# A change to a kernel

A Trainium2 kernel in Tile. Each change is traced through the code before it is run; then its result is given, and at the end why.

## The inputs

From the reference program:

~~~python
D_MODEL = 1024
BATCH = 1
SEQ = 512
DEPTH = 1
HEAD_DIM = 64
SSD_HEADS = 16
SSD_GROUPS = 2
SSD_STATE = 128
SSD_CONV = 4
SSD_CHUNK = 128
SSD_WIDTH = SSD_HEADS * HEAD_DIM
SSD_BC_WIDTH = SSD_GROUPS * SSD_STATE
SSD_XBC_WIDTH = SSD_WIDTH + 2 * SSD_BC_WIDTH
FOX_HEADS = 16
FOX_WIDTH = FOX_HEADS * HEAD_DIM
Q_BLOCK = 128
MIX_WIDTH = SSD_WIDTH + FOX_WIDTH
D_FF = 2816
FFN_CONV = 3
NORM_EPS = 1e-6
Z_END = SSD_WIDTH
XBC_END = Z_END + SSD_XBC_WIDTH
DT_END = XBC_END + SSD_HEADS
Q_END = DT_END + FOX_WIDTH
K_END = Q_END + FOX_WIDTH
V_END = K_END + FOX_WIDTH
IN_COLS = V_END + FOX_HEADS
kernel_name = 'hybrid_ssd_fox_convffn_layer'
_drawn_inputs = setup_inputs
def setup_inputs(seed: int = 0) -> dict:
    key = jax.random.key(seed)
    ks = jax.random.split(key, 20)
    L = DEPTH
    def nrm(k, shape, scale):
        return jax.random.normal(k, shape, jnp.float32) * scale
    def gain(k, n):
        return 1.0 + 0.02 * jax.random.normal(k, (L, n), jnp.float32)
    dt = jnp.exp(jax.random.uniform(ks[5], (L, SSD_HEADS), jnp.float32, math.log(1e-3), math.log(1e-1)))
    dt_bias = dt + jnp.log(-jnp.expm1(-dt))
    return {
        'x': nrm(ks[0], (BATCH, SEQ, D_MODEL), 1.0),
        'norm_mix_w': gain(ks[1], D_MODEL),
        'w_in': nrm(ks[2], (L, D_MODEL, IN_COLS), D_MODEL ** -0.5),
        'ssd_conv_w': nrm(ks[3], (L, SSD_CONV, SSD_XBC_WIDTH), SSD_CONV ** -0.5),
        'ssd_conv_b': nrm(ks[4], (L, SSD_XBC_WIDTH), 0.02),
        'ssd_dt_bias': dt_bias,
        'ssd_a_log': jnp.log(jax.random.uniform(ks[6], (L, SSD_HEADS), jnp.float32, 1.0, 16.0)),
        'ssd_d': 1.0 + 0.1 * jax.random.normal(ks[7], (L, SSD_HEADS), jnp.float32),
        'ssd_norm_w': gain(ks[8], SSD_WIDTH),
        'fox_f_bias': jax.random.uniform(ks[9], (L, FOX_HEADS), jnp.float32, 2.0, 5.0),
        'fox_q_norm_w': gain(ks[10], HEAD_DIM),
        'fox_k_norm_w': gain(ks[11], HEAD_DIM),
        'w_out': nrm(ks[12], (L, MIX_WIDTH, D_MODEL), MIX_WIDTH ** -0.5),
        'norm_ffn_w': gain(ks[13], D_MODEL),
        'w_up': nrm(ks[14], (L, D_MODEL, 2 * D_FF), D_MODEL ** -0.5),
        'ffn_conv_w': nrm(ks[15], (L, FFN_CONV, 2 * D_FF), FFN_CONV ** -0.5),
        'ffn_conv_b': nrm(ks[16], (L, 2 * D_FF), 0.02),
        'w_down': nrm(ks[17], (L, D_FF, D_MODEL), D_FF ** -0.5),
    }
def setup_inputs(seed=0):
    import zlib
    import numpy as np
    out = dict(_drawn_inputs(seed))
    spreads = {}
    factors = {'norm_mix_w': 2.676,
     'ssd_conv_b': 3.407,
     'ssd_norm_w': 4.867,
     'fox_q_norm_w': 8.0,
     'fox_k_norm_w': 8.0,
     'norm_ffn_w': 4.27,
     'ffn_conv_b': 4.466,
     'ssd_d': 22.612}
    for name, (base, spread) in spreads.items():
        noise = np.random.default_rng([zlib.crc32(name.encode()), seed]).standard_normal(out[name].shape)
        drawn = base * np.exp(spread * noise) if base else spread * noise
        out[name] = jnp.asarray(drawn.astype(out[name].dtype))
    for name, factor in factors.items():
        out[name] = (out[name] * factor).astype(out[name].dtype)
    return out
~~~

## The kernel

This version passes the check below.

~~~python
from contextlib import ExitStack
import concourse.bass as bass
import concourse.tile as tile
from concourse import mybir
from concourse._compat import with_exitstack
from concourse.masks import make_identity
F32 = mybir.dt.float32
F32R = mybir.dt.float32r
AF = mybir.ActivationFunctionType
ALU = mybir.AluOpType
AX = mybir.AxisListType
PSUM = bass.MemoryType.PSUM
P = 128
SEQ = 512
D = 1024
NK = D // P
NTB = SEQ // P
EPS = 1e-6
NEG = -1e30
SSD_HEADS = 16
GROUPS = 2
HPG = SSD_HEADS // GROUPS
FOX_GROUPS = 4
FOX_HPG = 4
HD = 64
D_FF = 2816
NFF = D_FF // P
AHEAD = 2000
WARM = 8
ACT_SQ = (1, 3, 5, 7)
LOW_PART = {
    "feat": "pddddddddp",
    "o0": "dp",
    "o2": "dp",
    "o4": "pd",
    "o5": "pd",
    "o7": "pd",
    "qk1": "dppd",
    "qk2": "pppd",
    "qk3": "dddd",
    "v0": "dd",
    "v1": "pd",
    "v2": "pd",
    "v3": "dd",
    "z1": "pdpd",
}
C_MIX, C_SCW, C_SCB, C_FCW, C_FCB, C_QW, C_KW, C_END = 0, 8, 56, 68, 200, 244, 245, 246
@with_exitstack
def tile_hybrid_layer(
    ctx: ExitStack,
    tc: tile.TileContext,
    x: bass.AP,
    xT: bass.AP,
    wdtf: bass.AP,
    wz: bass.AP,
    wxbc: bass.AP,
    wqkv: bass.AP,
    wout: bass.AP,
    wup: bass.AP,
    wdown: bass.AP,
    pcol: bass.AP,
    norm_ffn_w: bass.AP,
    pdtf: bass.AP,
    ftri: bass.AP,
    ssd_norm_w: bass.AP,
    ssd_d: bass.AP,
    out: bass.AP,
):
    nc = tc.nc
    act, dve, pool, pe = nc.scalar, nc.vector, nc.gpsimd, nc.tensor
    cp = ctx.enter_context(tc.tile_pool(name="cp", bufs=1))
    wp = ctx.enter_context(tc.tile_pool(name="wp", bufs=2))
    pg = ctx.enter_context(tc.tile_pool(name="pg", bufs=3, space=PSUM))
    pm = ctx.enter_context(tc.tile_pool(name="pm", bufs=4, space=PSUM))
    po = ctx.enter_context(tc.tile_pool(name="po", bufs=1, space=PSUM))
    dp = ctx.enter_context(tc.tile_pool(name="dp", bufs=1, space=bass.MemoryType.DRAM))
    cs_d = dp.tile([P, P], F32, tag="cs_d", name="cs_d")
    cf_d = dp.tile([16, NTB, P], F32, tag="cf_d", name="cf_d")
    def raw(ap):
        return ap.bitcast(F32)
    taken = {}
    def low_part(key):
        order = LOW_PART.get(key, "p")
        n = taken.get(key, 0)
        taken[key] = n + 1
        return dve if order[n % len(order)] == "d" else pool
    def load_split(src, sub=None):
        r = wp.tile([P, 1024], F32, tag="wraw", name="wraw", bufs=5)
        nc.sync.dma_start(r, src)
        h = wp.tile([P, 1024], F32R, tag="wh", name="wh")
        l = wp.tile([P, 1024], F32R, tag="wl", name="wl")
        act.copy(h, r)
        (sub or dve).tensor_tensor(out=l, in0=r, in1=raw(h), op=ALU.subtract)
        return h, l
    def mm3(o, ah, al, bh, bl, start, stop, grouped=True):
        kw = {} if grouped else {"skip_group_check": True}
        pe.matmul(o, ah, bh, start=start, stop=False, **kw)
        pe.matmul(o, ah, bl, start=False, stop=False, **kw)
        pe.matmul(o, al, bh, start=False, stop=stop, **kw)
    def bank(name="g"):
        return pg.tile([P, 512], F32, tag="g", name=name)
    def mbank(name="m"):
        return pm.tile([P, 512], F32, tag="m", name=name)
    def rsqrt(dst, src, scale, shape):
        dve.tensor_scalar(out=dst, in0=src, scalar1=scale, scalar2=EPS, op0=ALU.mult, op1=ALU.add)
        pool.tensor_tensor(out=dst, in0=dst, in1=mhalf[:, 0 : shape], op=ALU.pow)
    pc = cp.tile([P, C_END], F32, tag="pc", name="pc")
    ident = cp.tile([P, P], F32, tag="ident", name="ident")
    make_identity(nc, ident)
    ones = cp.tile([P, P], F32, tag="ones", name="ones")
    dve.memset(ones, 1.0)
    mhalf = cp.tile([P, 16], F32, tag="mhalf", name="mhalf")
    dve.memset(mhalf, -0.5)
    warm = cp.tile([P, 16], F32, tag="warm", name="warm")
    act.copy(warm, mhalf)
    x2 = cp.tile([P, NTB, D], F32, tag="x2", name="x2")
    def token_scale(rr, bc, ss, diag_pool):
        rsqrt(rr, ss, 1.0 / D, NTB)
        dg = diag_pool.tile([P, NTB, P], F32, tag="diag", name="diag", bufs=1)
        dve.tensor_mul(
            dg, ident[:, None, :].broadcast_to([P, NTB, P]), rr[:, :, None].broadcast_to([P, NTB, P])
        )
        ps = mbank("rbc")
        pe.matmul(ps, ones, dg.rearrange("p a b -> p (a b)"), start=True, stop=True)
        act.copy(bc, ps)
    pxt = ctx.enter_context(tc.tile_pool(name="pxt", bufs=1))
    actx = ExitStack()
    pa = actx.enter_context(tc.tile_pool(name="pa", bufs=1))
    xh = pxt.tile([P, NK, SEQ], F32R, tag="xh", name="xh")
    xl = pxt.tile([P, NK, SEQ], F32R, tag="xl", name="xl")
    R = pa.tile([P, SEQ], F32, tag="R", name="R")
    r = cp.tile([P, NTB], F32, tag="r", name="r")
    rhalf = cp.tile([P, NTB], F32, tag="rhalf", name="rhalf")
    dsk = pa.tile([P, SSD_HEADS], F32, tag="dsk", name="dsk")
    tokS = pa.tile([P, 2, NTB, 32], F32, tag="tokS", name="tokS")
    nacs = pa.tile([P, NTB, SSD_HEADS], F32, tag="nacs", name="nacs")
    eacs = pa.tile([P, NTB, SSD_HEADS], F32, tag="eacs", name="eacs")
    px_ctx = ExitStack()
    px = px_ctx.enter_context(tc.tile_pool(name="px", bufs=1))
    first = [wp.tile([P, 1024], F32R, tag=t, name=t) for t in ("wh", "wl")]
    wdt = px.tile([P, NK, 64], F32R, tag="wdt", name="wdt")
    def load_x(k):
        xr = px.tile([P, SEQ], F32, tag="xr", name="xr", bufs=NK)
        nc.sync.dma_start(xr, xT[k])
        return xr
    def load_first(half):
        c = slice(half * 512, (half + 1) * 512)
        w = px.tile([P, 512], F32, tag="wr", name="wr", bufs=2)
        nc.sync.dma_start(w, wxbc[8][:, c])
        return c, w
    def split_first(c, w):
        act.copy(first[0][:, c], w)
        dve.tensor_tensor(out=first[1][:, c], in0=w, in1=raw(first[0][:, c]), op=ALU.subtract)
    def split_x(k, xr):
        w = pc[:, C_MIX + k : C_MIX + k + 1]
        act.activation(xh[:, k, :], xr, AF.Copy, scale=w)
        dve.scalar_tensor_tensor(
            out=xl[:, k, :], in0=xr, scalar=w, in1=raw(xh[:, k, :]), op0=ALU.mult, op1=ALU.subtract
        )
    def load_dt():
        w = px.tile([P, NK, 32], F32, tag="wdr", name="wdr")
        nc.sync.dma_start(w.rearrange("p k m -> p (k m)"), wdtf)
        act.copy(wdt[:, :, 0:32], w)
        pool.tensor_tensor(out=wdt[:, :, 32:64], in0=w, in1=raw(wdt[:, :, 0:32]), op=ALU.subtract)
    pdt, b0, spin = bank(), bank(), bank()
    for _ in range(WARM):
        pe.matmul(spin[:, :P], ones, ones, start=True, stop=True)
    load_dt()
    sqs = []
    for k in range(NK):
        xr = load_x(k)
        if k == 0:
            nc.sync.dma_start(pc[:, 0:NK], pcol[:, 0:NK])
        split_x(k, xr)
        sq = px.tile([P, SEQ], F32, tag="sq", name="sq", bufs=NK)
        if k in ACT_SQ:
            act.activation(sq, xr, AF.Square)
        else:
            pool.tensor_tensor(out=sq, in0=xr, in1=xr, op=ALU.mult)
        sqs.append(sq)
        if k in (1, 3):
            split_first(*load_first(k // 2))
    for k in range(NK):
        pe.matmul(pdt[:64, :], wdt[:, k, :], xh[:, k, :], start=k == 0, stop=False, skip_group_check=True)
        pe.matmul(pdt[:32, :], wdt[:, k, 0:32], xl[:, k, :], start=False, stop=k == NK - 1, skip_group_check=True)
        c = slice(k * P, (k + 1) * P)
        mm3(b0, first[0][:, c], first[1][:, c], xh[:, k, :], xl[:, k, :], k == 0, k == NK - 1)
    nc.sync.dma_start(pc[:, NK:], pcol[:, NK:])
    qw8 = cp.tile([P, 1], F32, tag="qw8", name="qw8")
    dve.tensor_scalar(out=qw8, in0=pc[:, C_QW : C_QW + 1], scalar1=HD**-0.5, scalar2=None, op0=ALU.mult)
    kw = pc[:, C_KW : C_KW + 1]
    half_w = cp.tile([P, C_FCW], F32, tag="half_w", name="half_w")
    dve.tensor_scalar(out=half_w, in0=pc[:, 0:C_FCW], scalar1=0.5, scalar2=None, op0=ALU.mult)
    def feature_tile(src, o=None):
        h, l = src if isinstance(src, tuple) else load_split(src, sub=low_part("feat"))
        o = bank() if o is None else o
        for k in range(NK):
            mm3(
                o, h[:, k * P : (k + 1) * P], l[:, k * P : (k + 1) * P], xh[:, k, :], xl[:, k, :],
                k == 0, k == NK - 1,
            )
        return o
    second = load_split(wxbc[10], sub=low_part("second"))
    for k in range(1, NK):
        dve.tensor_add(sqs[0], sqs[0], sqs[k])
    with tc.high_priority(AHEAD):
        for tb in range(NTB):
            pe.matmul(spin[:, tb : tb + 1], sqs[0][:, tb * P : (tb + 1) * P], ones[:, 0:1], start=True, stop=True)
        token_scale(r, R, spin[:, 0:NTB], px)
    dve.tensor_scalar(out=rhalf, in0=r, scalar1=0.5, scalar2=None, op0=ALU.mult)
    px_ctx.close()
    def out_proj(pairs, m, halves=(0, 1)):
        for half in halves:
            ws = [load_split(wout[pair, half], sub=low_part("o%d" % pairs[0])) for pair in pairs]
            for tb in range(NTB):
                s = slice(tb * P, (tb + 1) * P)
                o = bank("po")
                for n, (h, l) in enumerate(ws):
                    for j in range(2):
                        k = 2 * n + j
                        c = slice(j * 512, (j + 1) * 512)
                        mm3(o, m[k][0][:, s], m[k][1][:, s], h[:, c], l[:, c], k == 0, k == 2 * len(pairs) - 1)
                dst = x2[:, tb, half * 512 : (half + 1) * 512]
                dve.tensor_add(dst, o, dst)
    pss_ctx = ExitStack()
    pss = pss_ctx.enter_context(tc.tile_pool(name="pss", bufs=1, reuse_waits="tile"))
    def tmp(tag, name):
        return pss.tile([P, 512], F32, tag=tag, name=name, bufs=4 if tag == "t" else 2)
    def dt_f():
        v = cp.tile([P, 3], F32, tag="v", name="v")
        nc.sync.dma_start(v, pdtf)
        carry = pss.tile([P, P], F32, tag="yt", name="carry", bufs=2)
        nc.sync.dma_start(carry, ftri)
        sgn = v[:, 0:1]
        sb = cp.tile([P, 1], F32, tag="sb", name="sb")
        dve.tensor_mul(sb, sgn, v[:, 1:2])
        mv = cp.tile([P, 1], F32, tag="mv", name="mv")
        act.activation(mv, v[:, 2:3], AF.Exp)
        dve.tensor_scalar(out=mv, in0=mv, scalar1=-1.0, scalar2=None, op0=ALU.mult)
        def pdtile(name):
            tags = {"u": "y", "e": "y", "den": "state", "q": "yt", "ser": "xdt", "ad": "state", "cs": "xdt"}
            return tmp(tags[name], name)[:, :P]
        u = pdtile("u")
        e = pdtile("e")
        for c in range(NTB):
            s, rows = slice(c * P, (c + 1) * P), slice(c * 32, (c + 1) * 32)
            act.copy(u[rows], pdt[32:64, s])
            dve.tensor_add(u[rows], pdt[0:32, s], u[rows])
            dve.tensor_mul(u[rows], u[rows], R[rows, s])
        dve.tensor_scalar(out=u, in0=u, scalar1=sgn, scalar2=sb, op0=ALU.mult, op1=ALU.add)
        dve.scalar_tensor_tensor(out=e, in0=u, scalar=-1.0, in1=u, op0=ALU.mult, op1=ALU.min)
        act.activation(e, e, AF.Exp)
        den = pdtile("den")
        dve.tensor_scalar(out=den, in0=e, scalar1=2.0, scalar2=None, op0=ALU.add)
        dve.reciprocal(den, den)
        dve.tensor_mul(e, e, den)
        q = pdtile("q")
        dve.tensor_mul(q, e, e)
        ser = pdtile("ser")
        dve.tensor_scalar(out=ser, in0=q, scalar1=1.0 / 17, scalar2=None, op0=ALU.mult)
        for n in (15, 13, 11, 9, 7, 5, 3):
            dve.scalar_tensor_tensor(out=ser, in0=ser, scalar=1.0 / n, in1=q, op0=ALU.add, op1=ALU.mult)
        dve.scalar_tensor_tensor(out=ser, in0=ser, scalar=1.0, in1=e, op0=ALU.add, op1=ALU.mult)
        dve.tensor_scalar(out=u, in0=u, scalar1=0.0, scalar2=None, op0=ALU.max)
        dve.scalar_tensor_tensor(out=ser, in0=ser, scalar=2.0, in1=u, op0=ALU.mult, op1=ALU.add)
        ad = pdtile("ad")
        dve.tensor_scalar(out=ad, in0=ser, scalar1=mv, scalar2=None, op0=ALU.mult)
        cs = pdtile("cs")
        dve.tensor_tensor_scan(out=cs, data0=ones, data1=ad, initial=0.0, op0=ALU.mult, op1=ALU.add)
        pt = mbank("pt")
        pe.matmul(pt[:, 256:257], carry, cs[:, P - 1 : P], start=True, stop=True)
        dve.tensor_scalar(out=cs, in0=cs, scalar1=pt[:, 256:257], scalar2=None, op0=ALU.add)
        nc.sync.dma_start(cs_d, cs)
        for c in range(NTB):
            nc.sync.dma_start(cf_d[:, c, :], cs[c * 32 + 16 : (c + 1) * 32, :])
        for j, t in enumerate((ser, cs)):
            pe.transpose(pt[:, j * P : (j + 1) * P], t, ident)
        dve.tensor_copy(tokS.rearrange("p a b c -> p (a b c)"), pt[:, 0:256])
        dve.tensor_scalar(out=nacs, in0=tokS[:, 1, :, 0:16], scalar1=-1.0, scalar2=None, op0=ALU.mult)
        act.activation(eacs, tokS[:, 1, :, 0:16], AF.Exp)
        nc.sync.dma_start(dsk, ssd_d[0:1, :].to_broadcast([P, SSD_HEADS]))
    def token_block(src, key="tb"):
        tiles = [bank("pq") for _ in range(2)]
        for kh in range(2):
            h, l = load_split(src[kh], sub=low_part(key))
            for b in range(2):
                for j in range(4):
                    k = 4 * kh + j
                    for c in range(2):
                        tb = 2 * b + c
                        s = slice(tb * P, (tb + 1) * P)
                        mm3(
                            tiles[b][:, c * 256 : (c + 1) * 256], xh[:, k, s], xl[:, k, s],
                            h[:, j * 256 : (j + 1) * 256], l[:, j * 256 : (j + 1) * 256],
                            k == 0 and c == 0, k == NK - 1, grouped=False,
                        )
        return tiles
    def ssd_proj(g):
        x_tok = [pss.tile([P, 512], F32, tag="x_tok", name="x_tok", bufs=7) for _ in range(NTB)]
        bT = pss.tile([P, SEQ], F32, tag="bT", name="bT", bufs=2)
        cT = pss.tile([P, SEQ], F32, tag="cT", name="cT", bufs=2)
        b_tok = pss.tile([P, NTB, P], F32, tag="b_tok", name="b_tok", bufs=2)
        gz = [pss.tile([P, 512], F32, tag="gz", name="gz", bufs=6) for _ in range(NTB)]
        for j in [8 + g, 10 + g] + list(range(4 * g, 4 * g + 4)):
            o = early.pop(j, None) or feature_tile(wxbc[j])
            xp = tmp("t", "xp")
            dve.tensor_mul(xp, o, R)
            dst = bT if j in (8, 9) else cT if j > 9 else tmp("t", "xs")
            cw = C_SCW + 4 * j
            act.activation(
                dst, xp, AF.Identity, scale=half_w[:, cw + 3 : cw + 4], bias=half_w[:, C_SCB + j : C_SCB + j + 1]
            )
            for s in range(1, 4):
                dve.scalar_tensor_tensor(
                    out=dst[:, s:], in0=xp[:, : SEQ - s], scalar=half_w[:, cw + 3 - s : cw + 4 - s], in1=dst[:, s:],
                    op0=ALU.mult, op1=ALU.add,
                )
            act.activation(xp, dst, AF.Tanh)
            dve.scalar_tensor_tensor(out=dst, in0=xp, scalar=1.0, in1=dst, op0=ALU.add, op1=ALU.mult)
            if j < 10:
                t = po.tile([P, 512], F32, tag="o", name="xT")
                for c in range(NTB):
                    pe.transpose(t[:, c * P : (c + 1) * P], dst[:, c * P : (c + 1) * P], ident)
                tv = t.rearrange("p (c f) -> p c f", c=NTB)
                if j < 8:
                    jj = j - 4 * g
                    for c in range(NTB):
                        act.copy(x_tok[c][:, jj * P : (jj + 1) * P], tv[:, c, :])
                else:
                    act.copy(b_tok, tv)
        for half in range(2):
            tiles = token_block(wz[2 * g + half], "z%d" % g)
            for tb in range(NTB):
                o = tiles[tb // 2][:, (tb % 2) * 256 : (tb % 2 + 1) * 256]
                dst = gz[tb][:, half * 256 : (half + 1) * 256]
                th = pss.tile([P, 256], F32, tag="th", name="th", bufs=2)
                act.activation(dst, o, AF.Copy, scale=rhalf[:, tb : tb + 1])
                act.activation(th, o, AF.Tanh, scale=rhalf[:, tb : tb + 1])
                dve.scalar_tensor_tensor(out=dst, in0=th, scalar=1.0, in1=dst, op0=ALU.add, op1=ALU.mult)
        return x_tok, bT, cT, b_tok, gz
    def heads(ap):
        return ap.rearrange("p (h d) -> p h d", h=HPG)
    def per_head(ap):
        return ap[:, :, None].broadcast_to([P, HPG, HD])
    def ssd_scan(g, x_tok, bT, cT, b_tok, gz):
        mh = pa.tile([P, 4, SEQ], F32R, tag="msh", name="msh")
        ml = pa.tile([P, 4, SEQ], F32R, tag="msl", name="msl")
        hs = slice(g * HPG, (g + 1) * HPG)
        nwb = pss.tile([P, 512], F32, tag="nwb", name="nwb", bufs=1)
        nc.sync.dma_start(nwb, ssd_norm_w[0:1, g * 512 : (g + 1) * 512].to_broadcast([P, 512]))
        state = None
        for c in range(NTB):
            s = slice(c * P, (c + 1) * P)
            sc = pss.tile([P, HPG, P], F32, tag="sc", name="sc", bufs=2)
            nc.sync.dma_start(sc, cs_d[None, c * 32 + g * HPG : c * 32 + (g + 1) * HPG, :].to_broadcast([P, HPG, P]))
            last = sc[:, :, P - 1]
            xdt = pss.tile([P, 512], F32, tag="xdt", name="xdt", bufs=2)
            pool.tensor_tensor(out=heads(xdt), in0=heads(x_tok[c]), in1=per_head(tokS[:, 0, c, hs]), op=ALU.mult)
            if c < NTB - 1:
                dte = pss.tile([P, 2, HPG], F32, tag="dte", name="dte", bufs=2)
                dve.tensor_sub(dte[:, 0, :], last, tokS[:, 1, c, hs])
                dve.tensor_copy(dte[:, 1, :], last)
                act.activation(dte, dte, AF.Exp)
            pool.affine_select(
                out=sc, in_=sc, pattern=[[0, HPG], [1, P]], compare_op=ALU.is_ge, fill=NEG, base=0,
                channel_multiplier=-1,
            )
            for h in range(HPG):
                act.activation(sc[:, h, :], sc[:, h, :], AF.Exp, bias=nacs[:, c, g * HPG + h : g * HPG + h + 1])
            cb = mbank("cb")
            pe.matmul(cb[:, :P], bT[:, s], cT[:, s], start=True, stop=True)
            dve.tensor_mul(sc, sc, cb[:, None, :P].broadcast_to([P, HPG, P]))
            yd = mbank("yd")
            for h in range(HPG):
                pe.matmul(yd[:, h * HD : (h + 1) * HD], sc[:, h, :], xdt[:, h * HD : (h + 1) * HD], start=True, stop=True)
            y = tmp("y", "y")
            pool.tensor_tensor(out=heads(y), in0=heads(x_tok[c]), in1=per_head(dsk[:, hs]), op=ALU.mult)
            dve.tensor_add(y, yd, y)
            if c > 0:
                yo = mbank("yo")
                pe.matmul(yo, cT[:, s], state, start=True, stop=True)
                t = tmp("yt", "yt")
                dve.tensor_mul(heads(t), heads(yo), per_head(eacs[:, c, hs]))
                dve.tensor_add(y, y, t)
            if c < NTB - 1:
                dve.tensor_mul(heads(xdt), heads(xdt), per_head(dte[:, 0, :]))
                st = mbank("st")
                pe.matmul(st, b_tok[:, c, :], xdt, start=True, stop=True)
                new = pss.tile([P, 512], F32, tag="state", name="state", bufs=2)
                if state is None:
                    dve.tensor_copy(new, st)
                else:
                    pool.tensor_tensor(out=heads(new), in0=heads(state), in1=per_head(dte[:, 1, :]), op=ALU.mult)
                    dve.tensor_add(new, st, new)
                state = new
            dve.tensor_mul(y, y, gz[c])
            ss = pss.tile([P, 1], F32, tag="ss", name="ss", bufs=2)
            t = tmp("yt", "yt")
            act.activation(t, y, AF.Square, accum_out=ss)
            rsqrt(ss, ss, 1.0 / 512, 1)
            dve.scalar_tensor_tensor(
                out=y, in0=y, scalar=ss, in1=nwb, op0=ALU.mult, op1=ALU.mult
            )
            tp = mbank("yT")
            for j in range(4):
                pe.transpose(tp[:, j * P : (j + 1) * P], y[:, j * P : (j + 1) * P], ident)
            tv = tp.rearrange("p (j f) -> p j f", j=4)
            act.copy(mh[:, :, s], tv)
            dve.tensor_sub(ml[:, :, s], tv, raw(mh[:, :, s]))
        return [(mh[:, j, :], ml[:, j, :]) for j in range(4)]
    pq_ctx = ExitStack()
    def qk_proj(gi, t):
        tiles = token_block(wqkv[gi, t], "qk%d" % gi)
        tok = pa.tile([P, NTB, 256], F32, tag="tok", name="tok", bufs=4)
        ms = pa.tile([P, 16], F32, tag="ms", name="ms", bufs=2)
        for tb in range(NTB):
            o = tiles[tb // 2][:, (tb % 2) * 256 : (tb % 2 + 1) * 256]
            act.activation(tok[:, tb, :], o, AF.Copy, scale=r[:, tb : tb + 1])
            sq = pa.tile([P, 256], F32, tag="sq", name="sq", bufs=2)
            act.activation(sq, o, AF.Square, scale=r[:, tb : tb + 1])
            dve.tensor_reduce(
                out=ms[:, tb * 4 : tb * 4 + 4], in_=sq.rearrange("p (a b) -> p a b", b=HD), op=ALU.add, axis=AX.X
            )
        rsqrt(ms, ms, 1.0 / HD, 16)
        tv = tok.rearrange("p t (h d) -> p (t h) d", d=HD)
        dve.tensor_mul(tv, tv, ms[:, :, None].broadcast_to([P, 16, HD]))
        return tok
    def v_proj(gi):
        tiles = token_block(wqkv[gi, 2], "v%d" % gi)
        v = [pa.tile([P, NTB, 2, 2 * HD], F32R, tag="v", name="v", bufs=4) for _ in range(2)]
        for pr in range(2):
            for tb in range(NTB):
                c = (tb % 2) * 256 + pr * P
                o = tiles[tb // 2][:, c : c + P].rearrange("p (h d) -> p h d", d=HD)
                act.activation(v[pr][:, tb, :, 0:HD], o, AF.Copy, scale=r[:, tb : tb + 1])
                dve.scalar_tensor_tensor(
                    out=v[pr][:, tb, :, HD:], in0=o, scalar=r[:, tb : tb + 1], in1=raw(v[pr][:, tb, :, 0:HD]),
                    op0=ALU.mult, op1=ALU.subtract,
                )
        return v
    LO, HI = slice(0, HD), slice(HD, P)
    HALVES = ((LO, HI), (HI, LO))
    QOFF = (0, 128, 384, 768)
    def fox_qk(pair, tq, tk):
        qs = [pf.tile([P, SEQ], F32R, tag="qs", name="qs", bufs=4) for _ in range(2)]
        ks = [pf.tile([P, 2, SEQ], F32R, tag="ks", name="ks", bufs=4) for _ in range(2)]
        pr = pair % 2
        for tok, w in ((tk, kw), (tq, qw8)):
            t = mbank("qkT")
            for tb in range(NTB):
                pe.transpose(t[:, tb * P : (tb + 1) * P], tok[:, tb, pr * P : (pr + 1) * P], ident)
            for hd, (own, other) in enumerate(HALVES):
                src, sw = t[own, :], w[own]
                if tok is tq:
                    h, l = qs[hd][own, :], qs[hd][other, :]
                else:
                    h, l = ks[hd][own, 0, :], ks[hd][own, 1, :]
                act.activation(h, src, AF.Copy, scale=sw)
                dve.scalar_tensor_tensor(out=l, in0=src, scalar=sw, in1=raw(h), op0=ALU.mult, op1=ALU.subtract)
                if tok is tk:
                    nc.sync.dma_start(raw(ks[hd][other, :, :]), raw(ks[hd][own, :, :]))
        osum = pf.tile([P, SEQ], F32, tag="osum", name="osum", bufs=2)
        return qs, ks, osum
    def fox_probs(head, qs, ks):
        cum = pf.tile([P, SEQ], F32, tag="cum", name="cum", bufs=2)
        nc.sync.dma_start(
            cum, cf_d.rearrange("h c t -> h (c t)")[head : head + 1, :].to_broadcast([P, SEQ])
        )
        nm = pf.tile([P, NTB], F32, tag="nm", name="nm", bufs=2)
        sm = pf.tile([P, NTB], F32, tag="sm", name="sm", bufs=2)
        bias = pf.tile([P, 1280], F32, tag="bias", name="bias", bufs=2)
        prob = pf.tile([P, 1280], F32, tag="prob", name="prob", bufs=2)
        for qb in range(NTB):
            n = (qb + 1) * P
            b = bias[:, QOFF[qb] : QOFF[qb] + n]
            edge = tokS[:, 1, qb, 16 + head : 17 + head]
            if qb == 0:
                act.activation(b, cum[:, :n], AF.Identity, scale=-1.0, bias=edge)
            else:
                (dve if qb == 2 else pool).tensor_scalar(
                    out=b, in0=cum[:, :n], scalar1=-1.0, scalar2=edge, op0=ALU.mult, op1=ALU.add
                )
            pool.affine_select(
                out=b[:, n - P :], in_=b[:, n - P :], pattern=[[-1, P]], compare_op=ALU.is_ge, fill=NEG, base=0,
                channel_multiplier=1,
            )
        for qb in range(NTB):
            n = (qb + 1) * P
            b = bias[:, QOFF[qb] : QOFF[qb] + n]
            p = prob[:, QOFF[qb] : QOFF[qb] + n]
            sps = mbank("S")
            qst = qs[:, qb * P : (qb + 1) * P]
            pe.matmul(sps[:, :n], qst, ks[:, 0, :n], start=True, stop=False)
            pe.matmul(sps[:, :n], qst, ks[:, 1, :n], start=False, stop=True)
            dve.tensor_tensor_reduce(
                out=p, in0=sps[:, :n], in1=b, scale=-1.0, scalar=-NEG, op0=ALU.add, op1=ALU.min,
                accum_out=nm[:, qb : qb + 1],
            )
            act.activation(p, p, AF.Exp, scale=-1.0, bias=nm[:, qb : qb + 1], accum_out=sm[:, qb : qb + 1])
        dve.reciprocal(sm, sm)
        for qb in range(NTB):
            p = prob[:, QOFF[qb] : QOFF[qb] + (qb + 1) * P]
            dve.tensor_scalar(out=p, in0=p, scalar1=sm[:, qb : qb + 1], scalar2=None, op0=ALU.mult)
        return prob
    def fox_values(head, prob, v, osum):
        lh = head % 2
        own, other = HALVES[head % 2]
        where = {}
        for n, kbs in enumerate(((0,), (1, 3), (2,))):
            w = sum(SEQ - kb * P for kb in kbs)
            t = mbank("pT")
            ph = pf.tile([P, w], F32R, tag="ph%d" % n, name="ph", bufs=2 if n == 0 else 1)
            pl = pf.tile([P, w], F32R, tag="pl%d" % n, name="pl", bufs=2 if n == 0 else 1)
            w = 0
            for kb in kbs:
                where[kb] = (ph, pl, w)
                for qb in range(kb, NTB):
                    o = QOFF[qb] + kb * P
                    pe.transpose(t[:, w : w + P], prob[:, o : o + P], ident)
                    w += P
            act.copy(ph, t[:, :w])
            dve.tensor_sub(pl, t[:, :w], raw(ph))
        o = po.tile([P, 512], F32, tag="o", name="o")
        for kb in range(NTB):
            ph, pl, w = where[kb]
            s = slice(w, w + SEQ - kb * P)
            cols = o[:, kb * P :]
            if kb < NTB - 1:
                passes = ((P, slice(0, P), ph), (HD, slice(0, HD), pl))
            else:
                passes = ((HD, slice(0, HD), ph), (HD, slice(HD, P), ph), (HD, slice(0, HD), pl))
            for n, (m, vc, pt) in enumerate(passes):
                pe.matmul(
                    cols[:m], v[:, kb, lh, vc], pt[:, s], start=kb == 0 and n == 0, stop=kb == NTB - 1,
                    skip_group_check=True,
                )
        act.copy(osum[own, :], o[other, :])
        dve.tensor_add(osum[own, :], o[own, :], osum[own, :])
        if head % 2 == 0:
            return None
        mh = pf.tile([P, SEQ], F32R, tag="mfh", name="mfh", bufs=2)
        ml = pf.tile([P, SEQ], F32R, tag="mfl", name="mfl", bufs=2)
        act.copy(mh, osum)
        dve.tensor_sub(ml, osum, raw(mh))
        return mh, ml
    def urgent():
        return tc.high_priority(AHEAD)
    early = {8: b0, 10: feature_tile(second), 0: feature_tile(wxbc[0], po.tile([P, 512], F32, tag="o", name="j0"))}
    dt_f()
    st0 = ssd_proj(0)
    with urgent():
        m0 = ssd_scan(0, *st0)
    for tb in range(NTB):
        nc.sync.dma_start(x2[:, tb, :], x[tb * P : (tb + 1) * P, :])
    st1 = ssd_proj(1)
    for pair in range(2):
        out_proj((pair,), m0[2 * pair : 2 * pair + 2])
    with urgent():
        m1 = ssd_scan(1, *st1)
    qk, vs = {}, {}
    def project(g):
        qk[g] = [qk_proj(g, 0), qk_proj(g, 1)]
    def project_v(g):
        vs[g] = v_proj(g)
    project(0)
    project_v(0)
    pss_ctx.close()
    pf_ctx = ExitStack()
    pf = pf_ctx.enter_context(tc.tile_pool(name="pf", bufs=1, reuse_waits="tile"))
    pairs, probs, mf = {}, {}, []
    def start_pair(p):
        with urgent():
            pairs[p] = fox_qk(p, *qk[p // 2])
    def start_head(n):
        qs, ks, _ = pairs[n // 2]
        with urgent():
            probs[n] = fox_probs(n, qs[n % 2], ks[n % 2])
    def end_head(n):
        with urgent():
            m = fox_values(n, probs.pop(n), vs[n // 4][n % 4 // 2], pairs[n // 2][2])
        if m is not None:
            mf.append(m)
    fillers = {0: ["q1"], 3: ["v1"], 4: ["q2", "v2"], 5: ["o0"], 8: ["q3"], 9: ["a", "o1"], 10: ["v3"], 12: ["o2"], 15: ["b"]}
    def fill(name):
        if name == "a":
            out_proj((2,), m1[0:2])
        elif name == "b":
            out_proj((3,), m1[2:4])
        elif name[0] == "q":
            project(int(name[1:]))
        elif name[0] == "v":
            project_v(int(name[1:]))
        else:
            g = int(name[1:])
            out_proj((4 + g,), mf[2 * g : 2 * g + 2])
    start_pair(0)
    start_head(0)
    start_head(1)
    for n in range(16):
        for f in fillers.get(n, ()):
            fill(f)
        if n % 2 == 0 and n < 14:
            start_pair(n // 2 + 1)
        end_head(n)
        if n + 2 < 16:
            start_head(n + 2)
    out_proj((7,), mf[6:8])
    hh = pxt.tile([P, NK, SEQ], F32R, tag="xh", name="hh")
    hl = pxt.tile([P, NK, SEQ], F32R, tag="xl", name="hl")
    nw = pa.tile([P, D], F32, tag="tok", name="nw", bufs=4)
    nc.sync.dma_start(nw, norm_ffn_w.to_broadcast([P, D]))
    for half in range(2):
        c = slice(half * 512, (half + 1) * 512)
        ks = slice(half * 4, half * 4 + 4)
        for tb in range(NTB):
            s = slice(tb * P, (tb + 1) * P)
            with urgent():
                xw = pa.tile([P, 512], F32, tag="tok", name="xw", bufs=4)
                (dve if (half, tb) == (1, 3) else pool).tensor_tensor(out=xw, in0=x2[:, tb, c], in1=nw[:, c], op=ALU.mult)
                t = mbank("hT")
                for j in range(4):
                    pe.transpose(t[:, j * P : (j + 1) * P], xw[:, j * P : (j + 1) * P], ident)
                tv = t.rearrange("p (j f) -> p j f", j=4)
                act.copy(hh[:, ks, s], tv)
                dve.tensor_sub(hl[:, ks, s], tv, raw(hh[:, ks, s]))
    pf_ctx.close()
    actx.close()
    pb = ctx.enter_context(tc.tile_pool(name="pb", bufs=1, reuse_waits="tile"))
    NH = NFF // 2
    HT = SEQ // 2
    N1, N2 = slice(0, 512), slice(512, 1024)
    def operand(slot=None):
        if slot is None:
            hl_ = [pb.tile([P, NH, HT], F32R, tag=t, name=t, bufs=2) for t in ("oh", "ol")]
            return hl_[0], hl_[1]
        pair_ = [pxt.tile([P, NK, SEQ], F32R, tag=t, name="o" + t) for t in ("xh", "xl")]
        return tuple(
            t.rearrange("p a b -> p (a b)")[:, 0 : NH * HT].rearrange("p (a b) -> p a b", b=HT) for t in pair_
        )
    a11, a12 = operand(), operand()
    a22 = pb.tile([P, NH, HT], F32, tag="a22", name="a22")
    S1, S2, S3, S4 = [pb.tile([P, NH, HT], F32, tag="S%d" % n, name="sum%d" % n) for n in (1, 2, 3, 4)]
    r2 = pb.tile([P, NTB], F32, tag="r2", name="r2")
    ss = pb.tile([P, NTB], F32, tag="ss", name="ss")
    UNITS = [(k, min(k + 2, NH)) for k in range(0, NH, 2)]
    B11, B12, B21, B22 = 0, 1, 2, 3
    def part(q, u):
        return wdown[q, :, UNITS[u][0] * 512 : UNITS[u][1] * 512]
    def load_unit(q, u):
        rw = wp.tile([P, 1024], F32, tag="wraw", name="wraw", bufs=5)
        nc.sync.dma_start(rw[:, 0 : (UNITS[u][1] - UNITS[u][0]) * 512], part(q, u))
        return rw
    turn = [0]
    def split_unit(u, src):
        n = (UNITS[u][1] - UNITS[u][0]) * 512
        where = pb if turn[0] % 3 == 2 else wp
        turn[0] += 1
        h = where.tile([P, 1024], F32R, tag="wh", name="wh")
        l = where.tile([P, 1024], F32R, tag="wl", name="wl")
        act.copy(h[:, :n], src[:, :n])
        dve.tensor_tensor(out=l[:, :n], in0=src[:, :n], in1=raw(h[:, :n]), op=ALU.subtract)
        return h, l
    pu_ctx = ExitStack()
    pu = pu_ctx.enter_context(tc.tile_pool(name="pu", bufs=1, reuse_waits="tile"))
    R2 = pu.tile([P, SEQ], F32, tag="R2", name="R2")
    def up_proj(fs, cuts):
        ws = [load_split(wup[f]) for f in fs]
        os = [bank("up") for _ in fs]
        w = SEQ // cuts
        for cut in range(cuts):
            s = slice(cut * w, (cut + 1) * w)
            for o, (h, l) in zip(os, ws):
                for k in range(NK):
                    ks = slice(k * P, (k + 1) * P)
                    mm3(
                        o[:, s], h[:, ks], l[:, ks], hh[:, k, s], hl[:, k, s], k == 0 and cut == 0, k == NK - 1,
                        grouped=cuts == 1,
                    )
        return os
    early = up_proj((0, NFF), 2)
    for tb in range(NTB):
        junk = pu.tile([P, D], F32, tag="junk", name="junk", bufs=2)
        act.activation(junk, x2[:, tb, :], AF.Square, accum_out=ss[:, tb : tb + 1])
    token_scale(r2, R2, ss, pu)
    def split_into(o, src, lo, hi):
        act.copy(o[0][:, lo:hi, :], src[:, lo:hi, :])
        dve.tensor_sub(o[1][:, lo:hi, :], src[:, lo:hi, :], raw(o[0][:, lo:hi, :]))
    def gated(j):
        both = []
        for part in range(2):
            f = part * NFF + j
            o = early[part] if j == 0 else up_proj((f,), 1)[0]
            xp = pu.tile([P, SEQ], F32, tag="up", name="up", bufs=3)
            dve.tensor_mul(xp, o, R2)
            a = pu.tile([P, SEQ], F32, tag="ua", name="ua", bufs=5)
            cw = C_FCW + 3 * f
            act.activation(a, xp, AF.Identity, scale=pc[:, cw + 2 : cw + 3], bias=pc[:, C_FCB + f : C_FCB + f + 1])
            for s in range(1, 3):
                dve.scalar_tensor_tensor(
                    out=a[:, s:], in0=xp[:, : SEQ - s], scalar=pc[:, cw + 2 - s : cw + 3 - s], in1=a[:, s:],
                    op0=ALU.mult, op1=ALU.add,
                )
            both.append(a)
        act.activation(both[0], both[0], AF.Silu)
        return both
    def sums(j, g, k, val):
        g1, g2 = g[:, 0:HT], g[:, HT:]
        pool.tensor_tensor(out=k, in0=k, in1=val, op=ALU.mult)
        k1, k2 = k[:, 0:HT], k[:, HT:]
        act.copy(a12[0][:, j, :], k1)
        dve.tensor_sub(a12[1][:, j, :], k1, raw(a12[0][:, j, :]))
        act.copy(a22[:, j, :], k2)
        pool.tensor_tensor(out=S1[:, j, :], in0=g2, in1=k2, op=ALU.subtract)
        pool.tensor_tensor(out=S2[:, j, :], in0=S1[:, j, :], in1=g1, op=ALU.subtract)
        pool.tensor_tensor(out=S4[:, j, :], in0=k1, in1=S2[:, j, :], op=ALU.add)
    for j in range(NH):
        g, val = gated(j)
        pool.tensor_tensor(out=g, in0=g, in1=val, op=ALU.mult)
        act.copy(a11[0][:, j, :], g[:, 0:HT])
        dve.tensor_sub(a11[1][:, j, :], g[:, 0:HT], raw(a11[0][:, j, :]))
        pool.tensor_tensor(out=S3[:, j, :], in0=g[:, 0:HT], in1=g[:, HT:], op=ALU.subtract)
        k, val = gated(j + NH)
        if j < NH - 1:
            sums(j, g, k, val)
    ready = [split_unit(u, load_unit(B11, u)) for u in range(3)]
    sums(NH - 1, g, k, val)
    pu_ctx.close()
    pt_ = ctx.enter_context(tc.tile_pool(name="pt", bufs=1, reuse_waits="tile"))
    T = [pt_.tile([P, 512 * (b - a)], F32, tag="T%d" % a, name="T%d" % a) for a, b in UNITS]
    def fresh(q, u):
        nc.sync.dma_start(T[u], part(q, u))
    def gather(q, u):
        nc.gpsimd.dma_start(T[u], part(q, u), accum_op=ALU.add)
    Y, Z, X1, X2 = (
        [mbank("Y") for _ in range(2)], [mbank("Z") for _ in range(2)], [bank("X") for _ in range(2)], None
    )
    ADD, SUB = ALU.add, ALU.subtract
    PRODUCTS = (
        (B11, None, Y, True, ((0, 0, ADD, False),)),
        (B21, None, X1, True, ((0, 0, ADD, True),)),
        (None, S1, Z, True, ((2, 512, ADD, False),)),
        (None, S2, Y, False, ((0, 512, SUB, False),)),
        (None, a22, X2, True, ((2, 0, ADD, False),)),
        (None, S3, Y, False, ((2, 0, ADD, True), (2, 512, SUB, True))),
        (B22, S4, Z, False, ((0, 512, ADD, True),)),
    )
    def next_sum(n, u):
        if n == 0:
            fresh(B11, u)
            gather(B12, u)
        elif n in (2, 3):
            gather(B22 if n == 2 else B21, u)
        elif n == 4:
            fresh(B22, u)
            gather(B12, u)
    ops = [a11, a12]
    for n, (quarter, _, tiles, start, adds) in enumerate(PRODUCTS):
        nxt = PRODUCTS[n + 1][1] if n + 1 < len(PRODUCTS) else None
        if nxt is not None:
            ops.append(operand(1 if n % 3 == 1 else None))
        tiles = [bank("X") for _ in range(2)] if tiles is None else tiles
        lhs = ops[n]
        final = n == len(PRODUCTS) - 1
        held = []
        for u, (lo, hi) in enumerate(UNITS):
            if n == 0 and u < len(ready):
                h, l = ready[u]
            else:
                h, l = split_unit(u, T[u] if quarter is None else load_unit(quarter, u))
            next_sum(n, u)
            if nxt is not None and u in (1, 2, 3):
                split_into(ops[n + 1], nxt, 4 * (u - 1), min(4 * u, NH))
            held.append((lo, hi, h, l))
            if u == len(UNITS) - 2:
                continue
            todo = [(k, i, b) for b in held for k in range(b[0], b[1]) for i in range(2)]
            held = []
            if u == len(UNITS) - 1:
                todo.sort(key=lambda t: t[1])
            for k, i, (lo_, _, h_, l_) in todo:
                c = slice((k - lo_) * 512, (k - lo_ + 1) * 512)
                s = slice(i * P, (i + 1) * P)
                mm3(
                    tiles[i], lhs[0][:, k, s], lhs[1][:, k, s], h_[:, c], l_[:, c], start and k == 0, k == NH - 1,
                    grouped=False,
                )
                if k == NH - 1:
                    for row, col, op, done in adds:
                        tb = row + i
                        cuts = 2 if final and i == 1 else 1
                        w = 512 // cuts
                        for cut in range(cuts):
                            c = slice(cut * w, (cut + 1) * w)
                            oc = slice(col + cut * w, col + (cut + 1) * w)
                            dve.tensor_tensor(out=x2[:, tb, oc], in0=x2[:, tb, oc], in1=tiles[i][:, c], op=op)
                            if done:
                                nc.sync.dma_start(out[tb * P : (tb + 1) * P, oc], x2[:, tb, oc])
def _feature(w, np):
    k, n = w.shape
    return np.ascontiguousarray(w.reshape(k // 128, 128, n // 128, 128).transpose(2, 1, 0, 3)).reshape(n // 128, 128, k)
def _pairs(w, np):
    k, n = w.shape
    return np.ascontiguousarray(w.reshape(k // 256, 2, 128, n // 512, 512).transpose(0, 3, 2, 1, 4)).reshape(
        k // 256, n // 512, 128, 1024
    )
def _lay_out(i, np):
    w_in = i["w_in"][0]
    x = i["x"][0]
    def cols(v):
        return v.reshape(-1, 128).T
    def taps(v):
        t, n = v.shape
        return v.reshape(t, n // 128, 128).transpose(2, 1, 0).reshape(128, -1)
    dt, f = w_in[:, 2560:2576], w_in[:, 5648:5664]
    dtf = np.concatenate([dt, f], axis=1)
    qw, kw = i["fox_q_norm_w"][0], i["fox_k_norm_w"][0]
    pcol = np.concatenate(
        [
            cols(i["norm_mix_w"][0]), taps(i["ssd_conv_w"][0]), cols(i["ssd_conv_b"][0]),
            taps(i["ffn_conv_w"][0]), cols(i["ffn_conv_b"][0]), np.concatenate([qw, qw])[:, None],
            np.concatenate([kw, kw])[:, None],
        ],
        axis=1,
    )
    db, fb, al = i["ssd_dt_bias"][0], i["fox_f_bias"][0], i["ssd_a_log"][0]
    one = np.ones(16, np.float32)
    rows = [np.concatenate([one, -one]), np.concatenate([db, fb]), np.concatenate([al, np.zeros_like(al)])]
    pdtf = np.tile(np.stack(rows, axis=1), (4, 1))
    ftri = np.kron(np.triu(np.ones((4, 4), np.float32), 1), np.diag(np.repeat(np.float32([0, 1]), 16)))
    return {
        "x": x,
        "xT": x.T.reshape(8, 128, 512),
        "wdtf": dtf.reshape(8, 128, 32).transpose(1, 0, 2).reshape(128, 256),
        "wz": w_in[:, 0:1024].reshape(2, 4, 128, 4, 256).transpose(3, 0, 2, 1, 4).reshape(4, 2, 128, 1024),
        "wxbc": _feature(w_in[:, 1024:2560], np),
        "wqkv": w_in[:, 2576:5648].reshape(2, 4, 128, 3, 4, 256).transpose(4, 3, 0, 2, 1, 5).reshape(4, 3, 2, 128, 1024),
        "wout": _pairs(i["w_out"][0], np),
        "wup": _feature(i["w_up"][0], np),
        "wdown": i["w_down"][0].reshape(2, 11, 128, 2, 512).transpose(0, 3, 2, 1, 4).reshape(4, 128, 5632),
        "pcol": pcol,
        "norm_ffn_w": i["norm_ffn_w"],
        "pdtf": pdtf,
        "ftri": ftri,
        "ssd_norm_w": i["ssd_norm_w"],
        "ssd_d": i["ssd_d"],
    }
def kernel(**inputs):
    import numpy as _np
    import concourse.bacc as _bacc
    from concourse.bass_utils import run_bass_kernel_spmd as _run
    nc = _bacc.Bacc("TRN2", target_bir_lowering=False, num_devices=1, dynamic_dma_scratch_size=1024)
    arrays, args = {}, {}
    laid = _lay_out({k: _np.asarray(v) for k, v in inputs.items()}, _np)
    for name, a in laid.items():
        a = _np.ascontiguousarray(a)
        arrays[f"in_{name}_dram"] = a
        args[name] = nc.dram_tensor(f"in_{name}_dram", a.shape, mybir.dt.from_np(a.dtype), kind="ExternalInput").ap()
    o = nc.dram_tensor("out_0_dram", (SEQ, D), F32, kind="ExternalOutput").ap()
    with tile.TileContext(nc, schedule_with_timeline_sim=True) as tc:
        tile_hybrid_layer(tc, **args, out=o)
    res = _run(nc, [arrays], core_ids=[0])
    return res.results[0]["out_0_dram"].reshape(1, SEQ, D)
~~~

## The check

Each version is built for the chip and then run in the instruction-level simulator with its race detector on. The run must end, and the outputs must be finite and agree with the reference within bounds. A version can fail by a data race, a semaphore race, a deadlock, NaN or inf, wrong values, a read of memory that it has not written, or a refusal by the build. The simulator fills memory that was never written with NaN and refuses most reads of bytes that still belong to an earlier tile. Tile gives a tile its slot at its first write; tiles of one tag take their slots in the order in which the code first writes them, while other ready work may be reordered; a deadlock over slots is found when the kernel is built.

## Change 1, to the kernel above

~~~diff
--- before.py
+++ after.py
@@ -30,10 +30,11 @@
 ACT_SQ = (1, 3, 5, 7)
 LOW_PART = {
     "feat": "pddddddddp",
-    "o0": "dp",
-    "o2": "dp",
+    "o0": "d",
+    "o2": "d",
     "o4": "pd",
     "o5": "pd",
+    "o6": "pd",
     "o7": "pd",
     "qk1": "dppd",
     "qk2": "pppd",
@@ -87,8 +88,8 @@
     def load_split(src, sub=None):
         r = wp.tile([P, 1024], F32, tag="wraw", name="wraw", bufs=5)
         nc.sync.dma_start(r, src)
-        h = wp.tile([P, 1024], F32R, tag="wh", name="wh")
-        l = wp.tile([P, 1024], F32R, tag="wl", name="wl")
+        h = wp.tile([P, 1024], F32R, tag="wh", name="wh", bufs=3)
+        l = wp.tile([P, 1024], F32R, tag="wl", name="wl", bufs=3)
         act.copy(h, r)
         (sub or dve).tensor_tensor(out=l, in0=r, in1=raw(h), op=ALU.subtract)
         return h, l
@@ -137,7 +138,7 @@
     eacs = pa.tile([P, NTB, SSD_HEADS], F32, tag="eacs", name="eacs")
     px_ctx = ExitStack()
     px = px_ctx.enter_context(tc.tile_pool(name="px", bufs=1))
-    first = [wp.tile([P, 1024], F32R, tag=t, name=t) for t in ("wh", "wl")]
+    first = [wp.tile([P, 1024], F32R, tag=t, name=t, bufs=3) for t in ("wh", "wl")]
     wdt = px.tile([P, NK, 64], F32R, tag="wdt", name="wdt")
     def load_x(k):
         xr = px.tile([P, SEQ], F32, tag="xr", name="xr", bufs=NK)
@@ -212,16 +213,23 @@
     def out_proj(pairs, m, halves=(0, 1)):
         for half in halves:
             ws = [load_split(wout[pair, half], sub=low_part("o%d" % pairs[0])) for pair in pairs]
-            for tb in range(NTB):
-                s = slice(tb * P, (tb + 1) * P)
-                o = bank("po")
+            banks = {}
+            for t0 in (0, 2):
                 for n, (h, l) in enumerate(ws):
-                    for j in range(2):
-                        k = 2 * n + j
-                        c = slice(j * 512, (j + 1) * 512)
-                        mm3(o, m[k][0][:, s], m[k][1][:, s], h[:, c], l[:, c], k == 0, k == 2 * len(pairs) - 1)
-                dst = x2[:, tb, half * 512 : (half + 1) * 512]
-                dve.tensor_add(dst, o, dst)
+                    for tb in (t0, t0 + 1):
+                        s = slice(tb * P, (tb + 1) * P)
+                        if n == 0:
+                            banks[tb] = bank("po")
+                        for j in range(2):
+                            k = 2 * n + j
+                            c = slice(j * 512, (j + 1) * 512)
+                            mm3(
+                                banks[tb], m[k][0][:, s], m[k][1][:, s], h[:, c], l[:, c],
+                                k == 0, k == 2 * len(pairs) - 1,
+                            )
+                        if n == len(ws) - 1:
+                            dst = x2[:, tb, half * 512 : (half + 1) * 512]
+                            dve.tensor_add(dst, banks[tb], dst)
     pss_ctx = ExitStack()
     pss = pss_ctx.enter_context(tc.tile_pool(name="pss", bufs=1, reuse_waits="tile"))
     def tmp(tag, name):
@@ -427,16 +435,15 @@
         return tok
     def v_proj(gi):
         tiles = token_block(wqkv[gi, 2], "v%d" % gi)
-        v = [pa.tile([P, NTB, 2, 2 * HD], F32R, tag="v", name="v", bufs=4) for _ in range(2)]
-        for pr in range(2):
-            for tb in range(NTB):
-                c = (tb % 2) * 256 + pr * P
-                o = tiles[tb // 2][:, c : c + P].rearrange("p (h d) -> p h d", d=HD)
-                act.activation(v[pr][:, tb, :, 0:HD], o, AF.Copy, scale=r[:, tb : tb + 1])
-                dve.scalar_tensor_tensor(
-                    out=v[pr][:, tb, :, HD:], in0=o, scalar=r[:, tb : tb + 1], in1=raw(v[pr][:, tb, :, 0:HD]),
-                    op0=ALU.mult, op1=ALU.subtract,
-                )
+        v = pa.tile([P, NTB, 4, 2 * HD], F32R, tag="v", name="v", bufs=2)
+        for tb in range(NTB):
+            c = (tb % 2) * 256
+            o = tiles[tb // 2][:, c : c + 256].rearrange("p (h d) -> p h d", d=HD)
+            act.activation(v[:, tb, :, 0:HD], o, AF.Copy, scale=r[:, tb : tb + 1])
+            dve.scalar_tensor_tensor(
+                out=v[:, tb, :, HD:], in0=o, scalar=r[:, tb : tb + 1], in1=raw(v[:, tb, :, 0:HD]),
+                op0=ALU.mult, op1=ALU.subtract,
+            )
         return v
     LO, HI = slice(0, HD), slice(HD, P)
     HALVES = ((LO, HI), (HI, LO))
@@ -503,7 +510,7 @@
             dve.tensor_scalar(out=p, in0=p, scalar1=sm[:, qb : qb + 1], scalar2=None, op0=ALU.mult)
         return prob
     def fox_values(head, prob, v, osum):
-        lh = head % 2
+        lh = head % 4
         own, other = HALVES[head % 2]
         where = {}
         for n, kbs in enumerate(((0,), (1, 3), (2,))):
@@ -553,8 +560,7 @@
     for tb in range(NTB):
         nc.sync.dma_start(x2[:, tb, :], x[tb * P : (tb + 1) * P, :])
     st1 = ssd_proj(1)
-    for pair in range(2):
-        out_proj((pair,), m0[2 * pair : 2 * pair + 2])
+    out_proj((0, 1), m0)
     with urgent():
         m1 = ssd_scan(1, *st1)
     qk, vs = {}, {}
@@ -577,15 +583,16 @@
             probs[n] = fox_probs(n, qs[n % 2], ks[n % 2])
     def end_head(n):
         with urgent():
-            m = fox_values(n, probs.pop(n), vs[n // 4][n % 4 // 2], pairs[n // 2][2])
+            m = fox_values(n, probs.pop(n), vs[n // 4], pairs[n // 2][2])
         if m is not None:
             mf.append(m)
-    fillers = {0: ["q1"], 3: ["v1"], 4: ["q2", "v2"], 5: ["o0"], 8: ["q3"], 9: ["a", "o1"], 10: ["v3"], 12: ["o2"], 15: ["b"]}
+    fillers = {
+        0: ["q1"], 3: ["v1"], 4: ["q2", "v2"], 5: ["o0"], 8: ["q3"], 9: ["a0", "o1"], 10: ["v3"], 12: ["o2"],
+        15: ["a1"],
+    }
     def fill(name):
-        if name == "a":
-            out_proj((2,), m1[0:2])
-        elif name == "b":
-            out_proj((3,), m1[2:4])
+        if name[0] == "a":
+            out_proj((2, 3), m1, halves=(int(name[1:]),))
         elif name[0] == "q":
             project(int(name[1:]))
         elif name[0] == "v":
@@ -650,13 +657,10 @@
         rw = wp.tile([P, 1024], F32, tag="wraw", name="wraw", bufs=5)
         nc.sync.dma_start(rw[:, 0 : (UNITS[u][1] - UNITS[u][0]) * 512], part(q, u))
         return rw
-    turn = [0]
     def split_unit(u, src):
         n = (UNITS[u][1] - UNITS[u][0]) * 512
-        where = pb if turn[0] % 3 == 2 else wp
-        turn[0] += 1
-        h = where.tile([P, 1024], F32R, tag="wh", name="wh")
-        l = where.tile([P, 1024], F32R, tag="wl", name="wl")
+        h = wp.tile([P, 1024], F32R, tag="wh", name="wh", bufs=3)
+        l = wp.tile([P, 1024], F32R, tag="wl", name="wl", bufs=3)
         act.copy(h[:, :n], src[:, :n])
         dve.tensor_tensor(out=l[:, :n], in0=src[:, :n], in1=raw(h[:, :n]), op=ALU.subtract)
         return h, l
~~~

### Trace

1. Hunks in order.
- `LOW_PART`: "o0" and "o2" become "d", and "o6" gets "pd". This picks the engine for the `l` subtraction.
- `load_split`, `first`: tags `wh` and `wl` in `wp` go from 2 to 3 slots.
- `out_proj`: loop re-nested. It can keep two `g` banks open and may hold several weight pairs.
- `v_proj`: one `[P, NTB, 4, 128]` tile with 2 slots replaces two half-size tiles with 4 slots. `fox_values` uses `head % 4`.
- `m0` is projected by one call. `m1` is projected by "a0" and "a1", each one half of the columns.
- `split_unit`: always `wp`, 3 slots; the `pb` pair of `wh`/`wl` disappears.

2. Engines. `(sub or dve).tensor_tensor(out=l, in0=r, in1=raw(h)...)` has all operands in SBUF starting at partition 0, so either engine is legal. "o6" previously fell to "p". The `taken` counter wraps by `n % len(order)`, and length 1 gives index 0.

3. SBUF, first phase, bytes per partition, each tile rounded to 32.
- `cp`: 992+512+512+64+64+16384 (`x2`)+32+32+32+288+3·32 = 19008.
- `wp`: 5·4096 + 3·4096 + 3·4096 = 45056.
- `pxt`: 32768.
- `pa`: 2048 + 64 + 1024 + 256 + 256 + 8192·2 (`msh`, `msl`) + 16384 (`tok`) + 128 + 2048 + 2·8192 (`v`) = 54976.
- `pss`: `yt`, `y`, `state`, `xdt` 16384; `t` 8192; `x_tok` 14336; `bT`, `cT`, `b_tok` 12288; `gz` 12288; `th` 2048; `nwb` 2048; `sc` 8192; `dte` 128; `ss` 64. Sum 75968.
Total 227776. The Trainium skill gives 224 KiB active, 229376. The kernel asks for `dynamic_dma_scratch_size=1024`, leaving 228352 if that counts per partition. The margin is 576 bytes.

4. Is the scratch really that small? The previous FFN phase tests it: `cp`+`wp`+`pxt` = 19008+36864+32768 = 88640. Old `pb` = 22528·2 + 11264·5 + 64 + 8192 = 109632. `pu` = 2048+8192+6144+10240+2048 (`diag`) = 28672. Sum 226944, and that version passed, so a 16 KiB reservation is excluded. The new peak is 832 bytes above that proven one. Small hidden constants of the builder are not printed; up to 576 bytes of them are affordable. A residual risk stays here.

5. Other phases. `pf`: `qs` 8192, `ks` 16384, `osum` and `cum` 8192, `nm`/`sm` 128, `bias` and `prob` 20480, `ph*`/`pl*` 14336, `mfh`/`mfl` 8192: 75904, 64 below `pss`. The FFN phase moves 8192 from `pb` to `wp`, so 226944 again. The `px` phase is 41984 in place of `pss`, smaller.

6. `out_proj((0, 1), m0)`. For half 0, `ws` holds two `h`/`l` pairs: two of three slots per tag. t0=0, n=0: tb 0 takes a bank, k=0 starts with `k == 0`; k=1 continues; tb 1 takes a second bank. n=1: k=2, then k=3 with stop `k == 3`; the add reads the finished bank. t0=2 takes banks three and one, the latter after tb 0's add. Could the open groups clear each other? `has_written` clearing covers one bank, and `bank()` gives each tb its own. `m0` has four entries, so k=3 is in range.

7. Is a cycle over slots possible? The first matmul needs only pair 0's weights, and n=1 needs pair 1's, which has a free slot with 3 available. No third pair is needed before these release. At most two of three banks are held. The call for pair 4+g or 7 holds one pair and one bank at a time. The urgent scan and fox work draws on `pm` and `po`, none of it on `g`, `wh` or `wl`.

8. `msh` has one slot. `ssd_scan(1, ...)` writes it after `out_proj((0, 1), m0)` in code; tile release makes its first write wait for all of those matmuls. Those need `wout`, `x2` and `g` banks. The `x2` DMAs come earlier, so nothing there depends on scan 1. `m1` now lives until "a1" at n=15; no later tile uses `msh`/`msl` before `actx.close()`.

9. Coverage of `x2`. Pairs 0 and 1, both halves: one call. Pairs 2 and 3: "a0" does half 0 at n=9, "a1" half 1 at n=15. Pairs 4, 5, 6: "o0", "o1", "o2"; pair 7 last. `name[0] == "a"` is tested before the final else, and `int(name[1:])` gives 0 or 1. Every contribution is added once, before `hh` reads `x2`.

10. Does "a0" ahead of "o1" jam `mfh` (2 slots)? Head 9 writes the fifth pair's `mh`, which needs slots last read by "o1" (`mf[2:4]`). At n=9 "o1" is emitted before `end_head(9)`, and "a0" waits only on `m1`, complete long before. It drains.

11. `v_proj`. `o` is 256 columns viewed as 4×64; `v[:, tb, :, 0:HD]` is 4×64 strided, so shapes agree. The old source column was pr·128 + h·64; the new index 2·pr+h equals `head % 4`. Head 6: old pr=1, lh=0; new lh=2, column 128, the same. The matmul slice `v[:, kb, lh, vc]` remains 2-D with 128 or 64 columns. Both halves of every row are written before reading. ACT and DVE reading one bank: DVE also reads the `h` ACT just wrote, which orders them.

12. `v` slots. Group 0 and 1 fill both. "v2" at n=4 needs group 0, last read by `end_head(3)`, earlier in code. "v3" at n=10 needs group 1, last read by head 7. No later reader remains.

13. `split_unit`. `ready` takes all three slots; the last `load_split` users, `gated(21)`, precede it and their matmuls release. `sums` takes none. Product 0, u=3 waits for u=0's matmuls, emitted already. u=4 is held while u=5 splits: two slots of three. Next product u=0 takes the third; u=1 waits for the tail matmuls, earlier in code. Each of the six units writes `[:, :n]`; the last has n=512 and k=10 reads only columns 0 to 511, so no stale bytes.

14. `first` is written before any other `wh`/`wl`; `second` and `wxbc[0]` take slots two and three, and all `wp` uses of the tags say `bufs=3`.

15. Weighing: no fault of order, index or slots found. The riskiest new access is the three-unit `ready` hold in a three-slot tag, closed by product 0's u=0 matmuls preceding the fourth split. What remains is the 576-byte space margin, which would show as a build refusal. The forecast is that the version passes.

Verdict before the run: it passes the check (chance of passing: 83 in 100).

### Result

The version passed the check. It also gave the right result on a Trainium2 chip.

## Why change 1 passed

A near version deadlocked:

~~~text
DeadlockException: Deadlock detected!
Tile mfh_3827 (needed by I-3829, InstTensorCopy from kernel.py::549) is waiting for a slot of tag 'mfh' (without tag= or offset=, a tile's tag is its name) of pool 'pf' (bufs=2); all of that tag's slots are held by mfh_2865, mfh_3181.
Tile osum_3902 (needed by I-4397, InstTensorCopy from kernel.py::543) is waiting for a slot of tag 'osum' (without tag= or offset=, a tile's tag is its name) of pool 'pf' (bufs=2); all of that tag's slots are held by osum_2940, osum_3637.
[cut]
~~~

From that version to this one:

~~~diff
--- before.py
+++ after.py
@@ -33,7 +33,8 @@
     "o0": "d",
     "o2": "d",
-    "o4": "d",
-    "o6": "d",
-    "o7": "d",
+    "o4": "pd",
+    "o5": "pd",
+    "o6": "pd",
+    "o7": "pd",
     "qk1": "dppd",
     "qk2": "pppd",
@@ -587,12 +588,10 @@
             mf.append(m)
     fillers = {
-        0: ["q1"], 3: ["v1"], 4: ["q2", "v2"], 5: ["a0"], 8: ["q3"], 9: ["a1"], 10: ["v3"], 11: ["o0"], 13: ["o1"],
-        15: ["b"],
+        0: ["q1"], 3: ["v1"], 4: ["q2", "v2"], 5: ["o0"], 8: ["q3"], 9: ["a0", "o1"], 10: ["v3"], 12: ["o2"],
+        15: ["a1"],
     }
     def fill(name):
         if name[0] == "a":
             out_proj((2, 3), m1, halves=(int(name[1:]),))
-        elif name == "b":
-            out_proj((6,), mf[4:6])
         elif name[0] == "q":
             project(int(name[1:]))
@@ -600,5 +599,6 @@
             project_v(int(name[1:]))
         else:
-            out_proj((4, 5), mf[0:4], halves=(int(name[1:]),))
+            g = int(name[1:])
+            out_proj((4 + g,), mf[2 * g : 2 * g + 2])
     start_pair(0)
     start_head(0)
~~~

The place most easily broken is tag `mfh`, with `bufs=2` and one tile written per odd head. Each `out_proj((4 + g,), mf[2 * g : 2 * g + 2])` reads exactly two of those tiles, and the fillers emit it before the third write. "o0" at n=5 comes ahead of `end_head(5)`, "o1" at n=9 ahead of `end_head(9)`, and "o2" at n=12 ahead of head 13. The final `out_proj((7,), mf[6:8])` reads the last two.

The near version called `out_proj((4, 5), mf[0:4], halves=...)` at n=11 and 13. Heads 1 and 3 filled both slots. Head 5's tile then waited for readers placed later in the code, and those readers sat behind head 5 and also needed the tiles of heads 5 and 7. The message shows this: `mfh_3827` waits while `mfh_2865` and `mfh_3181` hold the slots. These are likely heads 5, 1 and 3.

The `osum` wait likely follows, since `act.copy(mh, osum)` cannot run and release its `osum`. The deciding rule comes from the message and the statement of the check: a tag has its fixed slots, filled in code order, and a held slot is freed only after its readers. Merging pairs 2 and 3 is safe because `m1` lies in `msh`/`msl`, outside this tag.

The trace in hindsight. Step 10 decided it: it placed "o1" before `end_head(9)` and found that "a0" needs only `m1`. Step 15 ranked the `ready` hold as riskiest, while the near run failed on the `mfh` schedule.

Step 11 is false in "DVE also reads the `h` ACT just wrote, which orders them". That dependency orders one `tb` only. DVE at tb 0 and ACT at tb 1 both read `tiles[0]`, and `h` does not order that pair. The Trainium skill's PSUM page counts such read pairs as collisions. The printed lines show no wait for the pair, so the ordering must come from the framework.

The result settles the 576-byte doubt of steps 3 and 4: 227776 bytes fit.

To carry over. When output projections are merged or moved, count for each few-slot operand tag how many tiles one call reads, and check that the call is emitted before the write that needs the next slot.
